# Ordering of the two-deep rotary-embedding scratch on the Vector engine during the Q/K projection blocks

A Trainium2 kernel in raw Bass, reviewed for correctness before it was run.

## The reference

~~~python
import math
import jax, jax.numpy as jnp
from jax import lax
import numpy as np
D_MODEL = 1024
BATCH = 1
SEQ = 256
DEPTH = 2
ATT_HEADS = 8
ATT_QK_DIM = 64
ATT_V_DIM = 2 * ATT_QK_DIM
ATT_QK_WIDTH = ATT_HEADS * 2 * ATT_QK_DIM
ATT_WIDTH = ATT_HEADS * ATT_V_DIM
Q_BLOCK = 128
ROPE_THETA = 10000.0
LAMBDA_STD = 0.1
CONV_WIDTH = D_MODEL
CONV_TAPS = 31
CONV_LN_EPS = 1e-5
RWKV_WIDTH = D_MODEL
RWKV_HEAD_DIM = 64
RWKV_HEADS = RWKV_WIDTH // RWKV_HEAD_DIM
DECAY_LORA = 64
AAA_LORA = 64
GATE_LORA = 128
RWKV_GN_EPS = 64e-5
ATT_IN = 2 * ATT_QK_WIDTH + ATT_WIDTH
CONV_IN = 2 * CONV_WIDTH
RWKV_IN = 3 * RWKV_WIDTH + DECAY_LORA + AAA_LORA + GATE_LORA
N_BRANCH = 3
GATE_IN = N_BRANCH * D_MODEL
C_IN = ATT_IN + CONV_IN + RWKV_IN + GATE_IN
PEER_HEADS = 8
PEER_TOPK = 16
N_KEYS = 128
N_EXPERTS = N_KEYS * N_KEYS
PEER_QUERY_DIM = 256
PEER_HALF = PEER_QUERY_DIM // 2
PEER_CHUNK = 128
NORM_EPS = 1e-6
MAX_POS_OFFSET = 4096
kernel_name = "hybrid_gated_diffattn_conformer_rwkv7_peer"
def rms_norm(x, gain, eps=NORM_EPS):
    xf = x.astype(jnp.float32)
    y = xf * lax.rsqrt(jnp.mean(xf * xf, axis=-1, keepdims=True) + eps)
    return (y * gain.astype(jnp.float32)).astype(x.dtype)
def modulate(h, shift, scale):
    return h * (1.0 + scale[:, None, :]) + shift[:, None, :]
def rope_tables(positions):
    half = ATT_QK_DIM // 2
    inv = ROPE_THETA ** (-jnp.arange(half, dtype=jnp.float32) / half)
    ang = positions.astype(jnp.float32)[..., None] * inv
    return jnp.cos(ang)[:, :, None, None, :], jnp.sin(ang)[:, :, None, None, :]
def apply_rope(t, cos, sin):
    half = t.shape[-1] // 2
    t1 = t[..., :half].astype(jnp.float32)
    t2 = t[..., half:].astype(jnp.float32)
    return jnp.concatenate([t1 * cos - t2 * sin, t2 * cos + t1 * sin], axis=-1).astype(t.dtype)
def diff_attention(q, k, v, lam, lam_init, head_gain):
    B, S, H, _, dk = q.shape
    dv = v.shape[-1]
    n_blocks = S // Q_BLOCK
    scale = dk ** -0.5
    kpos = jnp.arange(S)
    def block(i):
        qb = lax.dynamic_slice_in_dim(q, i * Q_BLOCK, Q_BLOCK, axis=1)
        s = jnp.einsum('bqhcd,bkhcd->bhcqk', qb, k).astype(jnp.float32) * scale
        qpos = i * Q_BLOCK + jnp.arange(Q_BLOCK)
        causal = kpos[None, :] <= qpos[:, None]
        s = jnp.where(causal, s, -jnp.inf)
        p = jax.nn.softmax(s, axis=-1)
        a = p[:, :, 0] - lam * p[:, :, 1]
        return jnp.einsum('bhqk,bkhd->bqhd', a.astype(v.dtype), v)
    o = lax.map(block, jnp.arange(n_blocks))
    o = jnp.moveaxis(o, 0, 1).reshape(B, S, H, dv)
    o = rms_norm(o, head_gain) * (1.0 - lam_init)
    return o.reshape(B, S, H * dv)
def conformer_conv(zc, conv_w, conv_b, ln_g, ln_b, w_o):
    a, g = jnp.split(zc, 2, axis=-1)
    u = a * jax.nn.sigmoid(g)
    y = lax.conv_general_dilated(
        u, conv_w[:, None, :], window_strides=(1,), padding=[(CONV_TAPS - 1, 0)],
        dimension_numbers=('NWC', 'WIO', 'NWC'), feature_group_count=CONV_WIDTH)
    y = (y + conv_b).astype(jnp.float32)
    mu = jnp.mean(y, axis=-1, keepdims=True)
    var = jnp.mean(jnp.square(y - mu), axis=-1, keepdims=True)
    y = (y - mu) * lax.rsqrt(var + CONV_LN_EPS) * ln_g + ln_b
    y = jax.nn.silu(y).astype(zc.dtype)
    return y @ w_o
def rwkv7_time_mix(zr, mu, w0, w2, a0, a2, g2, k_k, k_a, r_k, gn_g, gn_b, w_o):
    B, S, _ = zr.shape
    H, N = RWKV_HEADS, RWKV_HEAD_DIM
    z_prev = jnp.pad(zr, ((0, 0), (1, 0), (0, 0)))[:, :-1]
    z = zr + mu * (z_prev - zr)
    W = RWKV_WIDTH
    r, k, v, zw, za, zg = jnp.split(
        z, [W, 2 * W, 3 * W, 3 * W + DECAY_LORA, 3 * W + DECAY_LORA + AAA_LORA], axis=-1)
    w = -jax.nn.softplus(-(w0 + jnp.tanh(zw) @ w2)) - 0.5
    decay = jnp.exp(-jnp.exp(w.astype(jnp.float32)))
    a = jax.nn.sigmoid(a0 + za @ a2)
    g = jax.nn.sigmoid(zg) @ g2
    hd = lambda t: t.reshape(B, S, H, N)
    r, k, v, a, decay = hd(r), hd(k), hd(v), hd(a), hd(decay)
    kk = k * k_k.reshape(H, N)
    kkf = kk.astype(jnp.float32)
    kkf = kkf / jnp.maximum(jnp.linalg.norm(kkf, axis=-1, keepdims=True), 1e-12)
    k = k * (1.0 + (a - 1.0) * k_a.reshape(H, N))
    f32t = lambda t: jnp.moveaxis(t.astype(jnp.float32), 1, 0)
    xs = (f32t(r), f32t(decay), f32t(k), f32t(v), f32t(-kkf), f32t(kkf * a.astype(jnp.float32)))
    def step(state, inp):
        r_t, w_t, k_t, v_t, a_t, b_t = inp
        sa = jnp.einsum('bhij,bhj->bhi', state, a_t)
        state = (state * w_t[:, :, None, :] + sa[..., :, None] * b_t[:, :, None, :]
                 + v_t[..., :, None] * k_t[:, :, None, :])
        y_t = jnp.einsum('bhij,bhj->bhi', state, r_t)
        return state, y_t
    s0 = jnp.zeros((B, H, N, N), jnp.float32)
    _, y = lax.scan(step, s0, xs)
    y = jnp.moveaxis(y, 0, 1)
    ym = jnp.mean(y, axis=-1, keepdims=True)
    yv = jnp.mean(jnp.square(y - ym), axis=-1, keepdims=True)
    y = (y - ym) * lax.rsqrt(yv + RWKV_GN_EPS) * gn_g.reshape(H, N) + gn_b.reshape(H, N)
    bonus = jnp.sum((r * k * r_k).astype(jnp.float32), axis=-1, keepdims=True) * v.astype(jnp.float32)
    out = ((y + bonus).reshape(B, S, W)).astype(zr.dtype) * g
    return out @ w_o
def peer_ffn(h, w_q, key1, key2, u, v):
    B, S, D = h.shape
    T = B * S
    hf = h.reshape(T, D)
    q = (hf @ w_q).reshape(T, PEER_HEADS, 2, PEER_HALF)
    s1 = jnp.einsum('thd,nd->thn', q[:, :, 0], key1)
    s2 = jnp.einsum('thd,nd->thn', q[:, :, 1], key2)
    v1, i1 = lax.top_k(s1, PEER_TOPK)
    v2, i2 = lax.top_k(s2, PEER_TOPK)
    cand = (v1[..., :, None] + v2[..., None, :]).reshape(T, PEER_HEADS, PEER_TOPK * PEER_TOPK)
    cidx = (i1[..., :, None] * N_KEYS + i2[..., None, :]).reshape(T, PEER_HEADS, PEER_TOPK * PEER_TOPK)
    top, sel = lax.top_k(cand, PEER_TOPK)
    eid = jnp.take_along_axis(cidx, sel, axis=-1)
    gate = jax.nn.softmax(top.astype(jnp.float32), axis=-1).astype(h.dtype)
    nc = T // PEER_CHUNK
    def chunk(args):
        xc, ec, gc = args
        ug = u[ec]
        act = jax.nn.gelu(jnp.einsum('td,thkd->thk', xc, ug), approximate=False)
        return jnp.einsum('thk,thkd->td', gc * act, v[ec])
    out = lax.map(chunk, (hf.reshape(nc, PEER_CHUNK, D),
                          eid.reshape(nc, PEER_CHUNK, PEER_HEADS, PEER_TOPK),
                          gate.reshape(nc, PEER_CHUNK, PEER_HEADS, PEER_TOPK)))
    return out.reshape(B, S, D)
def setup_inputs(seed: int = 0) -> dict:
    key = jax.random.key(seed)
    ks = iter(jax.random.split(key, 64))
    L, D = DEPTH, D_MODEL
    nrm = lambda shape, s: jax.random.normal(next(ks), shape, jnp.float32) * s
    uni = lambda shape, lo, hi: jax.random.uniform(next(ks), shape, jnp.float32, lo, hi)
    x = nrm((BATCH, SEQ, D), 1.0)
    c = nrm((BATCH, D), 1.0)
    offset = jax.random.randint(next(ks), (BATCH, 1), 0, MAX_POS_OFFSET, dtype=jnp.int32)
    positions = (offset + jnp.arange(SEQ, dtype=jnp.int32)[None, :]).astype(jnp.int32)
    return {
        "x": x,
        "c": c,
        "positions": positions,
        "w_ada": nrm((L, D, 6 * D), 0.1 * D ** -0.5),
        "b_ada": nrm((L, 6 * D), 0.01),
        "norm1_g": 1.0 + nrm((L, D), 0.02),
        "w_in": nrm((L, D, C_IN), D ** -0.5),
        "lam_q1": nrm((L, ATT_QK_DIM), LAMBDA_STD),
        "lam_k1": nrm((L, ATT_QK_DIM), LAMBDA_STD),
        "lam_q2": nrm((L, ATT_QK_DIM), LAMBDA_STD),
        "lam_k2": nrm((L, ATT_QK_DIM), LAMBDA_STD),
        "att_head_g": 1.0 + nrm((L, ATT_HEADS, ATT_V_DIM), 0.02),
        "w_att_o": nrm((L, ATT_WIDTH, D), ATT_WIDTH ** -0.5),
        "conv_w": nrm((L, CONV_TAPS, CONV_WIDTH), CONV_TAPS ** -0.5),
        "conv_b": nrm((L, CONV_WIDTH), 0.01),
        "conv_ln_g": 1.0 + nrm((L, CONV_WIDTH), 0.02),
        "conv_ln_b": nrm((L, CONV_WIDTH), 0.01),
        "w_conv_o": nrm((L, CONV_WIDTH, D), CONV_WIDTH ** -0.5),
        "rwkv_mu": uni((L, RWKV_IN), 0.0, 1.0),
        "rwkv_w0": uni((L, RWKV_WIDTH), -5.0, 0.0),
        "rwkv_w2": nrm((L, DECAY_LORA, RWKV_WIDTH), 0.5 * DECAY_LORA ** -0.5),
        "rwkv_a0": nrm((L, RWKV_WIDTH), 0.1),
        "rwkv_a2": nrm((L, AAA_LORA, RWKV_WIDTH), 0.5 * AAA_LORA ** -0.5),
        "rwkv_g2": nrm((L, GATE_LORA, RWKV_WIDTH), GATE_LORA ** -0.5),
        "rwkv_k_k": 0.85 + nrm((L, RWKV_WIDTH), 0.02),
        "rwkv_k_a": 1.0 + nrm((L, RWKV_WIDTH), 0.02),
        "rwkv_r_k": nrm((L, RWKV_HEADS, RWKV_HEAD_DIM), 0.1),
        "rwkv_gn_g": 1.0 + nrm((L, RWKV_WIDTH), 0.02),
        "rwkv_gn_b": nrm((L, RWKV_WIDTH), 0.01),
        "w_rwkv_o": nrm((L, RWKV_WIDTH, D), RWKV_WIDTH ** -0.5),
        "w_out": nrm((L, D, D), D ** -0.5),
        "norm2_g": 1.0 + nrm((L, D), 0.02),
        "peer_w_q": nrm((L, D, PEER_HEADS * PEER_QUERY_DIM), D ** -0.5),
        "peer_key1": nrm((L, N_KEYS, PEER_HALF), PEER_HALF ** -0.5),
        "peer_key2": nrm((L, N_KEYS, PEER_HALF), PEER_HALF ** -0.5),
        "peer_u": nrm((L, N_EXPERTS, D), D ** -0.5),
        "peer_v": nrm((L, N_EXPERTS, D), PEER_HEADS ** -0.5),
        "final_g": 1.0 + nrm((D,), 0.02),
    }
def reference(x, c, positions, w_ada, b_ada, norm1_g, w_in, lam_q1, lam_k1, lam_q2, lam_k2,
              att_head_g, w_att_o, conv_w, conv_b, conv_ln_g, conv_ln_b, w_conv_o,
              rwkv_mu, rwkv_w0, rwkv_w2, rwkv_a0, rwkv_a2, rwkv_g2, rwkv_k_k, rwkv_k_a, rwkv_r_k,
              rwkv_gn_g, rwkv_gn_b, w_rwkv_o, w_out, norm2_g, peer_w_q, peer_key1, peer_key2,
              peer_u, peer_v, final_g):
    B, S, D = x.shape
    cos, sin = rope_tables(positions)
    c_act = jax.nn.silu(c)
    for l in range(DEPTH):
        ada = c_act @ w_ada[l] + b_ada[l]
        sh1, sc1, gt1, sh2, sc2, gt2 = jnp.split(ada, 6, axis=-1)
        h = modulate(rms_norm(x, norm1_g[l]), sh1, sc1)
        z = h @ w_in[l]
        z_att, z_conv, z_rwkv, z_gate = jnp.split(
            z, [ATT_IN, ATT_IN + CONV_IN, ATT_IN + CONV_IN + RWKV_IN], axis=-1)
        q, k, v = jnp.split(z_att, [ATT_QK_WIDTH, 2 * ATT_QK_WIDTH], axis=-1)
        q = apply_rope(q.reshape(B, S, ATT_HEADS, 2, ATT_QK_DIM), cos, sin)
        k = apply_rope(k.reshape(B, S, ATT_HEADS, 2, ATT_QK_DIM), cos, sin)
        v = v.reshape(B, S, ATT_HEADS, ATT_V_DIM)
        lam_init = 0.8 - 0.6 * math.exp(-0.3 * l)
        lam = (jnp.exp(jnp.sum(lam_q1[l].astype(jnp.float32) * lam_k1[l].astype(jnp.float32)))
               - jnp.exp(jnp.sum(lam_q2[l].astype(jnp.float32) * lam_k2[l].astype(jnp.float32)))
               + lam_init)
        y_att = diff_attention(q, k, v, lam, lam_init, att_head_g[l]) @ w_att_o[l]
        y_conv = conformer_conv(z_conv, conv_w[l], conv_b[l], conv_ln_g[l], conv_ln_b[l], w_conv_o[l])
        y_rwkv = rwkv7_time_mix(z_rwkv, rwkv_mu[l], rwkv_w0[l], rwkv_w2[l], rwkv_a0[l], rwkv_a2[l],
                                rwkv_g2[l], rwkv_k_k[l], rwkv_k_a[l], rwkv_r_k[l],
                                rwkv_gn_g[l], rwkv_gn_b[l], w_rwkv_o[l])
        g_att, g_conv, g_rwkv = jnp.split(jax.nn.sigmoid(z_gate), N_BRANCH, axis=-1)
        merged = g_att * y_att + g_conv * y_conv + g_rwkv * y_rwkv
        x = x + (1.0 + gt1[:, None, :]) * (merged @ w_out[l])
        h = modulate(rms_norm(x, norm2_g[l]), sh2, sc2)
        x = x + (1.0 + gt2[:, None, :]) * peer_ffn(h, peer_w_q[l], peer_key1[l], peer_key2[l],
                                                   peer_u[l], peer_v[l])
    return rms_norm(x, final_g)
_drawn_inputs = setup_inputs
def setup_inputs(seed=0):
    import zlib
    import numpy as np
    out = dict(_drawn_inputs(seed))
    spreads = {}
    factors = {'conv_ln_b': 3.239,
     'rwkv_k_k': 3.325,
     'rwkv_gn_g': 2.823,
     'rwkv_gn_b': 3.362,
     'final_g': 2.71}
    for name, (base, spread) in spreads.items():
        noise = np.random.default_rng([zlib.crc32(name.encode()), seed]).standard_normal(out[name].shape)
        drawn = base * np.exp(spread * noise) if base else spread * noise
        out[name] = __import__('jax').numpy.asarray(drawn.astype(out[name].dtype))
    for name, factor in factors.items():
        out[name] = (out[name] * factor).astype(out[name].dtype)
    return out
~~~

## The kernel before

This version failed with a data race:

~~~text
RaceCondition: Single-core race (core 0)
WRITE(region) without proper synchronization with prior op READ(region) which is DVE instruction #288, but this WRITE is only synchronized with DVE instructions through #283.
Prior Instruction I-5597 : DVE TensorTensor wait:S[bank_read1]>=6 out=[dt.float32@region_set+14848:[[32768, 128], [1, 256]]] in=[dt.float32@region_set+26868:[[32768, 128], [1, 256]], dt.float32@region_set+27636:[[32768, 128], [1, 256]]] op=AluOpType.add 
Current Instruction I-5600 : DVE TensorTensor wait:S[block_used]>=48 out=[dt.float32@region_set+26868:[[32768, 128], [1, 512]]] in=[dt.float32@ps_set+1536:[[4096, 128], [1, 512]], dt.float32@cos2_set:[[512, 128], [1, 512]]] op=AluOpType.mult 
~~~

Parts that the change does not touch are left out, as marked.

~~~python
from contextlib import ExitStack
import concourse.bass as bass
from concourse import mybir
import numpy as np
P = 128
T = 256
D = 1024
KD = D // P
TT = T // P
DEPTH = 2
H = 8
RH = 16
HN = 64
TAPS = 31
KEYS = 128
EPS = 1e-6
LN_EPS = 1e-5
GN_EPS = 64e-5
DECAY = float(np.exp(-0.5))
N_ADA, N_Z, N_O = 6 * D // T, 45, 4
ADA = 0
Z = ADA + N_ADA
Z_CONV, Z_RWKV, Z_QK, Z_V, Z_GATE = Z, Z + 8, Z + 21, Z + 29, Z + 33
ATT_O = Z + N_Z
CONV_O = ATT_O + N_O
LORA = CONV_O + N_O
RWKV_O = LORA + 1
W_OUT = RWKV_O + N_O
W_Q = W_OUT + N_O
PEER = W_Q + H * 2 * P // T
CHUNKS = KEYS
BLOCKS = PEER + CHUNKS
SLOTS = 4
BLK = KD * T
PRM = {}
# ... lines 36 to 41 left out
N_PRM = _n
CST = {}
# ... lines 44 to 48 left out
N_CST = _n
LEVELS = 7
GRP = 8
TAPS_AT_CONV, TAPS_AT_RWKV, TAPS_AT_QK, TAPS_AT_V = 4, 13, 3, 6
EARLY = 16
VEC_ROWS = 2
# ... lines 55 to 91 left out
def build(nc, stream, prm_dram, cst_dram, pos_dram, c_dram, fg_dram, x_dram, out_dram):
    F32, F32R, I32, U32 = mybir.dt.float32, mybir.dt.float32r, mybir.dt.int32, mybir.dt.uint32
    ACT, ALU = mybir.ActivationFunctionType, mybir.AluOpType
    X = mybir.AxisListType.X
    with ExitStack() as ctx:
        def sb(name, shape, dt=F32):
            return ctx.enter_context(nc.sbuf_tensor(name, shape, dt))
        def sem(name):
            return ctx.enter_context(nc.semaphore(name))
        region_at = -(-nc.sbuf_base // 32) * 32
        R = sb("region", [P, 32768])
# ... lines 103 to 109 left out
        sin2 = sb("sin2", [P, 2, T])
        fg = sb("fg", [P, KD])
        ada = sb("ada", [P, 48])
        gs = sb("gs", [P, 2, KD])
        gate1 = sb("gate1", [P, 2, KD])
        rstd = sb("rstd", [P, T])
        small = sb("small", [P, 256])
        route = sb("route", [P, 3, T])
        ps = ctx.enter_context(nc.psum_tensor("ps", [P, 8, 512], F32))
        def K(name):
            return cst[:, CST[name][0]:CST[name][1]]
        def V(name, i=None):
            a, b = PRM[name]
            return prm[:, a:b] if i is None else prm[:, a + i:a + i + 1]
        def view(off, *shape):
            n = int(np.prod(shape))
            ap = R[:, off:off + n]
            if len(shape) == 1:
                return ap
            names = "abcd"[:len(shape)]
            return ap.rearrange(f"p ({' '.join(names)}) -> p {' '.join(names)}", **{k: s for k, s in zip(names, shape)})
        ident, ones, head_ones = K("ident"), K("ones"), K("head_ones")
        blk = [ring[:, s, :].rearrange("p (k m) -> p k m", k=KD) for s in range(SLOTS)]
        eps = [cst[:, CST["eps"][0] + i:CST["eps"][0] + i + 1] for i in range(3)]
        gates = view(0, 24, T)
        merged = view(6144, KD, T)
        rw = view(8192, 26, T)
        qk = view(14848, 8, 2, T)
        vtok = view(18944, TT, D)
        upad = view(20992, KD, T + TAPS - 1)
        cy = view(23280, KD, T)
        zraw = view(25328, 2, 2, T + 1)
        glu = view(26356, 2, T)
        ropet = view(26868, 2, 2, 2, T)
        sc = view(25328, 4, T)
        at = view(26352, 2, T)
        atT = view(26864, 2, 2, P)
        sqw = view(28672, KD, T)
        oT = view(14848, KD, T)
        ao = view(30720, KD, T)
        csq = view(28672, KD, T)
        sg, Ls, ga, gg = view(14848, KD, T), view(16896, KD, T), view(18944, KD, T), view(20992, KD, T)
        AR = view(23040, KD, TT, 2, P)
        Bh, Kh = view(27136, KD, T), view(29184, KD, T)
        kkT = view(0, KD, T)
        bonus, yT = view(0, KD, T), view(2048, KD, T)
        rv = view(8192 + 4096, KD, T)
        vt = view(8192, TT, D)
        bt = view(8192 + 2048, D)
        kt = view(8192 + 3072, D)
        Gm = view(14848, GRP, 4, P)
        XY = view(18944, GRP, 2, P)
        Z1 = view(31232, GRP, P)
        Ct = hT[:, 0:4, :].rearrange("p a (b c) -> p (a b) c", b=2)
        rhs_u = hT[:, 4:6, :].rearrange("p a (b c) -> p (a b) c", c=HN)[:, 0:8, :]
        uu = hT[:, 6:8, :].rearrange("p a (b c) -> p (a b) c", c=HN)[:, 0:8, :]
        smid = view(32256, 4, HN)
        sqx = view(0, KD, T)
        q2 = view(0, 16, T)
        scs = view(4096, H, 4, KEYS)
        wk = view(8192, 4, KEYS)
        cand = view(8704, TT, 16, 16)
        cwk = view(9216, TT, 16, 16)
        tv = view(9728, 2 * TT * H, 16)
        ti = view(10240, 2 * TT * H, 16)
        tif = view(10752, 2 * TT * H, 16)
        top = view(11264, TT * H, 16)
        seli = view(11520, TT * H, 16)
        ab = view(11776, 2, T)
        abf = view(12288, 2, T)
        i12 = view(12800, TT, 3, P)
        eq = view(16384, 2, T, 16)
        C = [view(16384 * tt, KEYS, P) for tt in range(TT)]
        hot_at = -(-nc.sbuf_base // 32) * 32
        hot = sb("hot", [P, 2, 8, P])
        act_s = hot[:, 0, :, :].rearrange("p a c -> p (a c)").rearrange("p (n t) -> p n t", n=4)
        act_w = hot[:, 1, :, :].rearrange("p a c -> p (a c)").rearrange("p (n t) -> p n t", n=4)
        def over(at, name, off, *shape, dt=F32R):
            return nc.alloc_sbuf_tensor_at(name, [P, *shape], dt, offset=at + 4 * off)
        def peer(name, off, *shape, dt=F32R):
            return over(region_at, name, off, *shape, dt=dt)
        zh_hi, zh_lo = over(hot_at, "zh_hi", 0, KD, T), peer("zh_lo", 28928, KD, T)
        zw_hi, zw_lo = peer("zw_hi", 0, 3, KD, T), over(ring_at, "zw_lo", 0, SLOTS, KD, T)
        h_hi, h_lo = peer("h_hi", 0, KD, T), peer("h_lo", 2048, KD, T)
        u_hi, u_lo = peer("u_hi", 4096, 2, D), peer("u_lo", 6144, 2, D)
        v_hi, v_lo = peer("v_hi", 8192, 4, D), peer("v_lo", 12288, 4, D)
        w_hi, w_lo = peer("w_hi", 16384, 2, T), peer("w_lo", 16896, 2, T)
        c_row = peer("c_row", 17408, 4, T, dt=F32)
        gates_dram = nc.dram_tensor("gate_rows", (KEYS, P, T), F32, kind="Internal").ap()
        c_row1 = view(4096, D)
        ada_prod = view(5120, 8, D)
        ada_acc = sb("ada_acc", [P, 8])
        stag = sb("stag", [P, 2, 3, 16])
        zero = sb("zero", [P, P])
        landed = [sem(f"block_landed{s}") for s in range(SLOTS)]
        used = sem("block_used")
        bank_read = [sem(f"bank_read{b}") for b in range(4)]
        pe_ch, act_ch, dve_ch, pool_ch = sem("pe_own"), sem("act_own"), sem("dve_own"), sem("pool_own")
        prm_in = sem("prm_landed")
        stage = sem("stage_done")
        names = ("squares", "sumsq", "root", "h_ready", "ada_sum", "zraw_read", "glu_ready", "scores",
                 "scores_read", "masked", "probs", "maps", "maps_T", "maps_T_copied", "att_out", "att_out_copied", "head_root",
                 "lora_mm", "lora_read", "tok_T", "tok_T_copied", "pairs_mm", "pairs_masked", "z1_mm", "z1_copied", "ct_ready",
                 "dxy_mm", "dxy_added", "rhs_mm", "rhs_copied", "u_mm", "u_copied", "y_mm", "y_copied", "s_mm", "s_copied",
                 "key_mm", "key_read", "route_T", "route_copied", "hot_ready", "gates_mm", "gates_copied", "s_ready", "s_gelu",
                 "acc_ready", "red_mm", "kk_root", "zeroed", "lam_sum", "lam_exp", "att_squares", "conv_act", "lora_act",
                 "gn_squares", "ln_squares", "bonus_prod", "rwkv_out", "merged_ready", "normed", "ln_affine", "decay_sums",
                 "decays", "centred", "top_shifted", "top_exp", "route_ready", "staged", "c_silu", "zh_hi", "zh_split", "kk_unit",
                 "kh_ready", "zw_hi", "zw_lo", "row_hot", "pool_steps", "half_stored", "first_stored", "rest_stored", "u_hi",
                 "u_lo", "v_hi", "w_raw", "w_hi", "w_split", "mixed", "h_split")
        S = {n: sem(n) for n in names}
        layer_done, layer_go, seen = sem("layer_done"), sem("layer_go"), sem("layer_seen")
        cst_in, first, stored = sem("cst_landed"), sem("first_steps"), sem("stored")
        c_in = sem("c_landed")
        row_in = [sem(f"gate_row_landed{i}") for i in range(4)]
        cleared = [c_in, *row_in, *landed, used, *bank_read, pe_ch, act_ch, dve_ch, pool_ch, prm_in, stage, *S.values()]
        block = ctx.enter_context(nc.Block())
        def gi(n):
            return n - Z if n < LORA else n - Z - 1
        def bank(n):
            return gi(n) % 4
        def bank_wait(eng, n):
            if gi(n) // 4:
                eng.wait_ge(bank_read[bank(n)], gi(n) // 4)
        def was_read(eng, n):
            eng.wait_ge(bank_read[bank(n)], gi(n) // 4 + 1)
        def pair(n):
            return ps[:, bank(n), :].rearrange("p (a t) -> p a t", a=2)
        def gate_blocks(u, place):
            if place == 0:
                return [Z_GATE + (u if u < 4 else 4 + 2 * (u - 4))]
            return [Z_GATE + 5 + 2 * (u - 4)] if u >= 4 else []
        class Stages:
            def __init__(self, eng):
                self.eng, self.k = eng, 0
            def meet(self):
                self.k += 1
                self.eng.drain().then_inc(stage, 1)
                self.eng.wait_ge(stage, 4 * self.k)
        def layer_end(eng, l, clears=False):
            if not clears:
                eng.drain().then_inc(layer_done, 1)
                eng.wait_ge(layer_go, l + 1)
                eng.sem_inc(seen, 1)
            else:
                eng.drain()
                eng.wait_ge(layer_done, l * 4 + 4)
                eng.sem_inc(seen, 1)
                for s in cleared:
                    eng.sem_clear(s)
                eng.sem_inc(layer_go, 1)
        @block.sync
        def _(sp):
            sp.dma_start(cst[:, :], cst_dram).then_inc(cst_in, 16)
            sp.dma_start(small[:, :].bitcast(I32), pos_dram).then_inc(cst_in, 16)
            sp.dma_start(fg[:, :], fg_dram).then_inc(cst_in, 16)
            sp.dma_start(xT[:, :, :], x_dram).then_inc(cst_in, 16)
            with sp.Fori(0, DEPTH) as l:
                sp.dma_start(prm[:, :], prm_dram[l]).then_inc(prm_in, 16)
                sp.dma_start(c_row1, c_dram).then_inc(c_in, 16)
                for n in range(SLOTS):
                    sp.dma_start(ring[:, n, :], stream[l * BLOCKS + n]).then_inc(landed[n], 16)
                with sp.Fori(1, BLOCKS // SLOTS) as g:
                    for j in range(SLOTS):
                        sp.wait_ge(used, g * SLOTS + (j - SLOTS + 1))
                        sp.dma_start(ring[:, j, :], stream[l * BLOCKS + g * SLOTS + j]).then_inc(landed[j], 16)
                for n in range(BLOCKS // SLOTS * SLOTS, BLOCKS):
                    sp.wait_ge(used, n - SLOTS + 1)
                    sp.dma_start(ring[:, n % SLOTS, :], stream[l * BLOCKS + n]).then_inc(landed[n % SLOTS], 16)
                layer_end(sp, l)
            sp.wait_ge(S["normed"], 1)
            sp.dma_start(out_dram, hT[:, :, :]).then_inc(stored, 16)
            sp.wait_ge(stored, 16)
        @block.tensor
        def _(pe):
            mm = nc.tensor.matmul
            def arrived(n):
                pe.wait_ge(landed[n % SLOTS], 16 * (n // SLOTS + 1))
            def project(n, src, token_major=False):
                arrived(n)
                bank_wait(pe, n)
                w, o = blk[n % SLOTS], pair(n)
                for a in range(2):
                    for k in range(KD):
                        if token_major:
                            ins = mm(o[:, a, :], src[:, k, a * P:(a + 1) * P], w[:, k, :], start=k == 0, stop=k == KD - 1)
                        else:
                            ins = mm(o[:, a, :], w[:, k, a * P:(a + 1) * P], src[:, k, :], start=k == 0, stop=k == KD - 1)
                ins.then_inc(used, 1)
            def project_split(n, token_major=False):
                pe.wait_ge(S["zw_lo"], n - Z + 1)
                bank_wait(pe, n)
                o, wh, wl = pair(n), zw_hi[:, (n - Z) % 3], zw_lo[:, n % SLOTS]
                for a in range(2):
                    cols = slice(a * P, (a + 1) * P)
                    for i, (w, h) in enumerate(((wh, zh_hi), (wl, zh_hi), (wh, zh_lo))):
                        if n == Z and a == 0 and i == 2:
                            pe.wait_ge(S["zh_split"], 1)
                        for k in range(KD):
                            x, y = (h[:, k, cols], w[:, k, :]) if token_major else (w[:, k, cols], h[:, k, :])
                            ins = mm(o[:, a, :], x, y, start=k == 0 and i == 0, stop=k == KD - 1 and i == 2)
                ins.then_inc(used, 1)
            def norm_sum(count):
                pe.wait_ge(S["squares"], count)
                for k in range(KD):
                    ins = mm(ps[:, 4, 0:T], ones, sqx[:, k, :], start=k == 0, stop=k == KD - 1)
                ins.then_inc(S["sumsq"], 1)
            def head_sums(src, w):
                for k in range(KD):
# ... lines 319 to 325 left out
            with pe.Fori(0, DEPTH) as l:
                st = Stages(pe)
                norm_sum(1)
                pe.wait_ge(S["h_ready"], 1)
                pe.wait_ge(S["zh_hi"], 1)
                for n in range(Z, Z_GATE):
                    project_split(n, token_major=n >= Z_V)
                st.meet()
                for u in range(8):
# ... lines 335 to 338 left out
                    for g4 in range(4):
                        rows = slice(32 * g4, 32 * g4 + 32)
                        for half in range(2):
                            ins = mm(ps[:, 4 + g4, 0:nk], qk[rows, b, half, tt * P:(tt + 1) * P], qk[rows, 4 + b, half, 0:nk],
                                     start=half == 0, stop=half == 1)
                    ins.then_inc(S["scores"], 1)
                    for n in gate_blocks(u, 0):
                        project(n, hT)
# ... lines 347 to 482 left out
                norm_sum(2)
                pe.wait_ge(S["h_ready"], 2)
                def key_scores(h):
                    was_read(pe, W_Q + h)
# ... lines 487 to 518 left out
                pe.wait_ge(S["h_split"], 1)
                def scores(c, g=0):
                    pe.wait_ge(S["u_lo"], 4 * g + (c + 1))
                    if c >= 4:
# ... lines 523 to 528 left out
                def mix(c, g=0):
# ... lines 530 to 536 left out
                    ins.then_inc(S["mixed"], 1)
                scores(0)
                scores(1)
                for c in range(2):
                    scores(c + 2)
                    mix(c)
                with pe.Fori(0, CHUNKS // 4 - 1) as g:
                    for c in range(2, 6):
                        scores(c + 2, g)
                        mix(c, g)
                mix(CHUNKS - 2)
# ... lines 548 to 555 left out
        def _(act):
            A = nc.scalar.activation
            def norm_root(count):
                A(sqx, xT[:, :, :], ACT.Square).then_inc(S["squares"], 1)
                act.wait_ge(S["sumsq"], count)
                A(rstd[:, :], ps[:, 4, 0:T], ACT.Sqrt, bias=eps[0], scale=1.0 / D).then_inc(S["root"], 1)
            act.wait_ge(cst_in, 64)
            act.wait_ge(first, 1)
            A(sin2[:, 0, :], sin2[:, 0, :], ACT.Sin)
            A(cos2[:, 0, :], cos2[:, 0, :], ACT.Sin).then_inc(first, 1)
            with act.Fori(0, DEPTH) as l:
# ... lines 567 to 580 left out
                block_hi(Z + 1)
                act.wait_ge(S["h_ready"], 1)
                act.wait_ge(S["zeroed"], 1)
                block_hi(Z + 2)
                for n in range(Z, Z_GATE):
                    if not Z_QK <= n < Z_V:
                        act.wait_ge(used, n + 1)
                    if n < Z_RWKV:
                        i = n - Z_CONV
                        if i >= 2:
                            was_read(act, n - 2)
                        A(glu[:, i % 2, :], pair(n)[:, 1, :], ACT.Sigmoid).then_inc(S["glu_ready"], 1)
                    elif n < Z_QK:
                        i = n - Z_RWKV
                        if i >= 2:
                            act.wait_ge(S["zraw_read"], i - 1)
                        A(zraw[:, i % 2, :, 1:T + 1], pair(n), ACT.Copy).then_inc(bank_read[bank(n)], 1)
                    elif n >= Z_V:
# ... lines 599 to 632 left out
                act.wait_ge(S["red_mm"], 3)
                A(rstd[:, :], ps[:, 4, 0:T], ACT.Sqrt, bias=eps[1], scale=1.0 / D).then_inc(S["root"], 1)
                act.wait_ge(S["ln_affine"], 1)
                A(cy, cy, ACT.Silu).then_inc(S["conv_act"], 1)
# ... lines 637 to 686 left out
                A(Ls, ps[:, 4:8, :].rearrange("p b (a t) -> p (b a) t", a=2), ACT.Sqrt, bias=eps[2], scale=1.0 / HN)\
                    .then_inc(S["root"], 1)
                st.meet()
                norm_root(2)
# ... lines 691 to 761 left out
        def _(dve):
            vec = nc.vector
            def modulate(which, shift, count, gains=None):
                dve.wait_ge(S["root"], count)
                ch.join(vec.reciprocal(rstd[:, :], rstd[:, :]))
                for k in range(KD):
# ... lines 768 to 773 left out
                for k in range(KD):
                    ins = vec.tensor_scalar(hT[:, k, :], hT[:, k, :], ada[:, shift + k:shift + k + 1], None, ALU.add)
                ins.then_inc(S["h_ready"], 1)
            own = sem("dve_first")
            ch = Chain(dve, own)
# ... lines 779 to 781 left out
            ch.join(vec.tensor_copy(ang, small[:, :].bitcast(I32)))
            ch.join(vec.tensor_scalar(ang, ang, K("inv_freq"), None, ALU.mult))
            ch.join(vec.tensor_scalar(turns, ang, float(1.0 / (2 * np.pi)), 12582912.0, ALU.mult, ALU.add))
            ch.join(vec.tensor_scalar(turns, turns, 12582912.0, None, ALU.subtract))
            for part in two_pi_parts():
                ch.join(vec.scalar_tensor_tensor(ang, turns, -part, ang, ALU.mult, ALU.add))
            lim = 3.1415925
            vec.tensor_scalar(sin2[:, 0, :], ang, lim, -lim, ALU.min, ALU.max)
            ch.join(vec.tensor_scalar(cos2[:, 1, :], ang, float(np.pi / 2), None, ALU.add))
            ch.join(vec.tensor_scalar(cos2[:, 0, :], cos2[:, 1, :], lim, -2 * float(np.pi), ALU.is_gt, ALU.mult))
            ch.join(vec.tensor_tensor(cos2[:, 0, :], cos2[:, 0, :], cos2[:, 1, :], ALU.add))
            vec.tensor_scalar(cos2[:, 0, :], cos2[:, 0, :], lim, -lim, ALU.min, ALU.max).then_inc(first, 1)
            dve.wait_ge(first, 2)
            vec.tensor_copy(cos2[:, 1, :], cos2[:, 0, :])
            vec.tensor_scalar(sin2[:, 1, :], sin2[:, 0, :], -1.0, None, ALU.mult).then_inc(first, 1)
            dve.wait_ge(first, 3)
            with dve.Fori(0, DEPTH) as l:
                st, ch = Stages(dve), Chain(dve, dve_ch)
                dve.wait_ge(prm_in, 16)
                lam = V("lam").rearrange("p (a b c) -> p a b c", a=2, b=2)
                prod = small[:, 128:256].rearrange("p (a c) -> p a c", a=2)
                ch.join(vec.tensor_tensor(prod, lam[:, :, 0, :], lam[:, :, 1, :], ALU.mult))
                vec.tensor_reduce(small[:, 100:102], prod, X, ALU.add).then_inc(S["lam_sum"], 1)
                dve.wait_ge(S["c_silu"], 1)
                with dve.Fori(0, N_ADA // SLOTS) as g:
                    for j in range(SLOTS):
                        dve.wait_ge(landed[j], 16 * g + 16)
                        for a in range(2):
                            ins = vec.tensor_tensor_reduce(ada_prod[:, 2 * j + a], ring[:, j, a * D:(a + 1) * D], c_row1, 1.0, 0.0, ALU.mult, ALU.add,
                                                           ada_acc[:, 2 * j + a:2 * j + a + 1])
                        ins.then_inc(used, 1)
                    dve.wait_ge(used, g * SLOTS + SLOTS)
                    vec.tensor_tensor(ada[:, bass.ds(g * 8, 8)], ada_acc[:, :], prm[:, bass.ds(g * 8, 8)], ALU.add)\
                        .then_inc(S["ada_sum"], 1)
                    dve.wait_ge(S["ada_sum"], g + 1)
                for w in range(2):
                    vec.scalar_tensor_tensor(gs[:, w, :], ada[:, 24 * w + 8:24 * w + 16], 1.0, V("norm1_g" if w == 0 else "norm2_g"),
                                             ALU.add, ALU.mult)
                    ins = vec.tensor_scalar(gate1[:, w, :], ada[:, 24 * w + 16:24 * w + 24], 1.0, None, ALU.add)
                ch.join(ins)
                modulate(0, 0, 1)
                dve.wait_ge(S["h_ready"], 1)
                vec.tensor_copy(zh_hi[:, :, :], hT[:, :, :]).then_inc(S["zh_hi"], 1)
                def block_lo(n):
                    if n < Z_GATE:
                        dve.wait_ge(S["zw_hi"], n - Z + 1)
                        vec.tensor_tensor(zw_lo[:, n % SLOTS], blk[n % SLOTS], zw_hi[:, (n - Z) % 3].bitcast(F32), ALU.subtract)\
                            .then_inc(S["zw_lo"], 1)
                block_lo(Z)
                dve.wait_ge(S["zh_hi"], 1)
                vec.tensor_tensor(zh_lo[:, :, :], hT[:, :, :], zh_hi[:, :, :].bitcast(F32), ALU.subtract).then_inc(S["zh_split"], 1)
                block_lo(Z + 1)
                block_lo(Z + 2)
                dve.wait_ge(S["zeroed"], 1)
                lower, upper = range(KD // 2), range(KD // 2, KD)
                work = [(tap, lower) for tap in range(TAPS_AT_CONV)] + [(tap, upper) for tap in range(TAPS_AT_CONV)]
                work += [(tap, half) for tap in range(TAPS_AT_CONV, TAPS) for half in (lower, upper)]
                done = 0
                def taps(n):
                    nonlocal done
                    for tap, tiles_ in work[done:done + n]:
                        for k in tiles_:
                            if tap == 0:
                                ins = vec.tensor_scalar(cy[:, k, :], upad[:, k, 0:T], V("conv_w", k), V("conv_b", k), ALU.mult, ALU.add)
                            else:
                                ins = vec.scalar_tensor_tensor(cy[:, k, :], upad[:, k, tap:tap + T], V("conv_w", tap * KD + k),
                                                               cy[:, k, :], ALU.mult, ALU.add)
                        ch.join(ins)
                    done += n
                def of(n, i, parts):
                    return n * (i + 1) // parts - n * i // parts
                for i in range(8):
                    n = Z_CONV + i
                    dve.wait_ge(S["glu_ready"], i + 1)
                    vec.tensor_tensor(upad[:, i, TAPS - 1:], pair(n)[:, 0, :], glu[:, i % 2, :], ALU.mult)\
                        .then_inc(bank_read[bank(n)], 1)
                    block_lo(n + 3)
                    if i == 3:
                        for m in range(4):
                            was_read(dve, Z_CONV + m)
                    if 3 <= i < 7:
                        taps(of(TAPS_AT_CONV, i - 3, 4))
                for m in range(4, 8):
                    was_read(dve, Z_CONV + m)
                for i in range(13):
                    n = Z_RWKV + i
                    was_read(dve, n)
                    z = zraw[:, i % 2, :, :]
                    out = rw[:, 2 * i:2 * i + 2, :]
                    ch.sent(vec.tensor_tensor(out, z[:, :, 0:T], z[:, :, 1:T + 1], ALU.subtract))
                    block_lo(n + 3)
                    ch.settle()
                    for a in range(2):
                        ins = vec.scalar_tensor_tensor(out[:, a, :], out[:, a, :], V("mu", 2 * i + a), z[:, a, 1:T + 1], ALU.mult, ALU.add)
                    ins.then_inc(S["zraw_read"], 1)
                    taps(of(TAPS_AT_RWKV, i, 13))
                def rope_add(i):
                    was_read(dve, Z_QK + i)
                    t = ropet[:, i % 2, :, :, :]
                    vec.tensor_tensor(qk[:, i, 0, :], t[:, 0, 0, :], t[:, 1, 1, :], ALU.add)
                    vec.tensor_tensor(qk[:, i, 1, :], t[:, 0, 1, :], t[:, 1, 0, :], ALU.add)
                for i in range(8):
                    n = Z_QK + i
                    dve.wait_ge(used, n + 1)
                    vec.tensor_tensor(ropet[:, i % 2, 0, :, :], pair(n), cos2[:, :, :], ALU.mult)
                    vec.tensor_tensor(ropet[:, i % 2, 1, :, :], pair(n), sin2[:, :, :], ALU.mult).then_inc(bank_read[bank(n)], 1)
                    block_lo(n + 3)
                    if i:
                        rope_add(i - 1)
                    taps(of(TAPS_AT_QK, i, 8))
                rope_add(7)
                taps(TAPS_AT_V)
                st.meet()
                vec.tensor_scalar(small[:, 110:118], V("att_g"), V("lam_init", 1), None, ALU.mult)
                ch.join(vec.tensor_tensor(small[:, 104:105], small[:, 103:104], small[:, 102:103], ALU.subtract))
                ch.join(vec.tensor_tensor(small[:, 104:105], small[:, 104:105], V("lam_init", 0), ALU.subtract))
                done_in_z = done
                for u in range(8):
                    tt, b = u // 4, u % 4
                    nk = P * (tt + 1)
                    mask = K("causal")[:, P:] if tt == 0 else K("causal")
                    dve.wait_ge(S["scores"], u + 1)
                    if u:
                        dve.wait_ge(S["maps"], u)
                    for g4 in range(4):
                        ins = vec.scalar_tensor_tensor(sc[:, g4, 0:nk], ps[:, 4 + g4, 0:nk], 0.125, mask, ALU.mult, ALU.add)
                    ins.then_inc(S["scores_read"], 1)
                    dve.wait_ge(S["scores_read"], u + 1)
                    vec.tensor_reduce(small[:, 0:4], sc[:, :, 0:nk], X, ALU.max, negate=True).then_inc(S["masked"], 1)
                    left = of(2 * TAPS - done_in_z, u, 8)
                    taps(left // 2)
                    dve.wait_ge(S["probs"], u + 1)
                    ch.join(vec.reciprocal(small[:, 12:16], small[:, 8:12]))
                    sl = small[:, 12:16].rearrange("p (a b) -> p a b", b=2)
                    ch.join(vec.tensor_scalar(sl[:, :, 1], sl[:, :, 1], small[:, 104:105], None, ALU.mult))
                    if u:
                        dve.wait_ge(S["maps_T"], u)
                    for j in range(2):
                        ins = vec.tensor_scalar(at[:, j, 0:nk], sc[:, 2 * j, 0:nk], small[:, 12 + 2 * j:13 + 2 * j], None, ALU.mult)
                    ch.join(ins)
                    for j in range(2):
                        ins = vec.scalar_tensor_tensor(at[:, j, 0:nk], sc[:, 2 * j + 1, 0:nk], small[:, 13 + 2 * j:14 + 2 * j],
                                                       at[:, j, 0:nk], ALU.mult, ALU.add)
                    ins.then_inc(S["maps"], 1)
                    taps(left - left // 2)
                st.meet()
                dve.wait_ge(S["head_root"], 1)
                ch.join(vec.reciprocal(sqw, sqw))
                for h in range(H):
                    ins = vec.scalar_tensor_tensor(oT[:, h, :], ao[:, h, :], small[:, 110 + h:111 + h], sqw[:, h, :], ALU.mult, ALU.mult)
                ch.join(ins)
                st.meet()
                dve.wait_ge(S["red_mm"], 2)
                for k in range(KD):
                    ins = vec.scalar_tensor_tensor(cy[:, k, :], ps[:, 4, 0:T], -1.0 / D, cy[:, k, :], ALU.mult, ALU.add)
                ch.join(ins)
                vec.tensor_tensor(csq, cy, cy, ALU.mult).then_inc(S["ln_squares"], 1)
                for i in range(4):
                    n = ATT_O + i
                    dve.wait_ge(used, n + 1)
                    vec.tensor_tensor(merged[:, 2 * i:2 * i + 2, :], pair(n), gates[:, 2 * i:2 * i + 2, :], ALU.mult)\
                        .then_inc(bank_read[bank(n)], 1)
                dve.wait_ge(S["root"], 2)
                ch.join(vec.reciprocal(rstd[:, :], rstd[:, :]))
                for k in range(KD):
                    ins = vec.tensor_tensor(cy[:, k, :], cy[:, k, :], rstd[:, :], ALU.mult)
                ch.join(ins)
                for k in range(KD):
                    ins = vec.tensor_scalar(cy[:, k, :], cy[:, k, :], V("ln_g", k), V("ln_b", k), ALU.mult, ALU.add)
                ins.then_inc(S["ln_affine"], 1)
                for i in range(4):
                    n = CONV_O + i
                    t = csq[:, 2 * i:2 * i + 2, :]
                    dve.wait_ge(used, n + 1)
                    if i == 0:
                        was_read(dve, ATT_O + 3)
                    vec.tensor_tensor(t, pair(n), gates[:, 8 + 2 * i:10 + 2 * i, :], ALU.mult).then_inc(bank_read[bank(n)], 1)
                    was_read(dve, n)
                    ins = vec.tensor_tensor(merged[:, 2 * i:2 * i + 2, :], merged[:, 2 * i:2 * i + 2, :], t, ALU.add)
                ch.join(ins)
                st.meet()
                kk, rk, kv = rw[:, 8:16, :], rw[:, 0:8, :], rw[:, 16:24, :]
                for k in range(KD):
                    ins = vec.tensor_scalar(kkT[:, k, :], kk[:, k, :], V("k_k", k), None, ALU.mult)
                ch.join(ins)
                ch.join(vec.tensor_tensor(yT, kkT, kkT, ALU.mult))
                for m in range(4):
                    dve.wait_ge(S["lora_read"], m + 1)
                    for k in (2 * m, 2 * m + 1):
                        vec.tensor_tensor_scan(Ls[:, k, :], K("scan_keep"), sg[:, k, :], 0.0, ALU.mult, ALU.add)
                        ins = vec.tensor_scalar(Kh[:, k, :], ga[:, k, :], 1.0, V("k_a", k), ALU.subtract, ALU.mult)
                ch.join(ins)
                st.meet()
                Lt = Ls.rearrange("p k (t q) -> p (k t) q", t=TT)
                mid = small[:, 16:32]
                ch.join(vec.tensor_copy(mid, Lt[:, :, HN - 1]))
                ch.join(vec.tensor_tensor(Lt, Lt, mid.rearrange("p (a o) -> p a o", o=1).broadcast_to([P, 16, P]), ALU.subtract))
                m2, end = mid.rearrange("p (k t) -> p k t", t=TT), Lt.rearrange("p (k t) q -> p k t q", t=TT)
                vec.tensor_tensor(small[:, 56:64], end[:, :, 0, P - 1], m2[:, :, 1], ALU.add)
                vec.tensor_tensor(sg, Ls, sg, ALU.subtract).then_inc(S["decay_sums"], 1)
                ch.join(vec.scalar_tensor_tensor(kk, Kh, 1.0, kk, ALU.add, ALU.mult))
                dve.wait_ge(S["kk_root"], 1)
                ch.join(vec.tensor_scalar(yT, yT, 1e-12, None, ALU.max))
                ch.join(vec.reciprocal(yT, yT))
                vec.tensor_tensor(kkT, kkT, yT, ALU.mult).then_inc(S["kk_unit"], 1)
# ... lines 987 to 1042 left out
                vec.scalar_tensor_tensor(yT, banks, -1.0 / HN, yT, ALU.mult, ALU.add).then_inc(S["centred"], 1)
                dve.wait_ge(S["root"], 3)
                ch.join(vec.reciprocal(Ls, Ls))
                ch.join(vec.tensor_tensor(yT, yT, Ls, ALU.mult))
# ... lines 1047 to 1199 left out
        def _(pool):
            gp = nc.gpsimd
            with pool.Fori(0, DEPTH) as l:
                st = Stages(pool)
                pool.wait_ge(S["h_ready"], 1)
                gp.memset(zraw[:, :, :, 0:1], 0.0)
                gp.memset(upad[:, :, 0:TAPS - 1], 0.0).then_inc(S["zeroed"], 1)
# ... lines 1207 to 1243 left out
def lay_out(inputs):
    f = lambda n: np.asarray(inputs[n])
    L = DEPTH
# ... lines 1247 to 1298 left out
def kernel(**inputs):
# ... lines 1300 to 1303 left out
    args = [nc.dram_tensor(f"in_{n}", a.shape, mybir.dt.from_np(a.dtype), kind="ExternalInput").ap() for n, a in arrays.items()]
    out = nc.dram_tensor("out", (P, KD, T), mybir.dt.float32, kind="ExternalOutput").ap()
# ... lines 1306 to 1309 left out
~~~

## The change

The Q/K projection writes each block's cosine and sine products into one half of the double-buffered `ropet`, and the adds that form `qk` run one trip later so that they do not stall the queue. The change gives those adds a semaphore, `rope_added`. From the third trip on, the Vector engine waits until the adds that read the same half two blocks earlier have finished. The semaphore belongs to `names`, so it is cleared with the others at the end of each layer.

~~~diff
--- before.py
+++ after.py
@@ -206,9 +206,9 @@
         bank_read = [sem(f"bank_read{b}") for b in range(4)]
         pe_ch, act_ch, dve_ch, pool_ch = sem("pe_own"), sem("act_own"), sem("dve_own"), sem("pool_own")
         prm_in = sem("prm_landed")
         stage = sem("stage_done")
-        names = ("squares", "sumsq", "root", "h_ready", "ada_sum", "zraw_read", "glu_ready", "scores",
+        names = ("squares", "sumsq", "root", "h_ready", "ada_sum", "zraw_read", "glu_ready", "rope_added", "scores",
                  "scores_read", "masked", "probs", "maps", "maps_T", "maps_T_copied", "att_out", "att_out_copied", "head_root",
                  "lora_mm", "lora_read", "tok_T", "tok_T_copied", "pairs_mm", "pairs_masked", "z1_mm", "z1_copied", "ct_ready",
                  "dxy_mm", "dxy_added", "rhs_mm", "rhs_copied", "u_mm", "u_copied", "y_mm", "y_copied", "s_mm", "s_copied",
                  "key_mm", "key_read", "route_T", "route_copied", "hot_ready", "gates_mm", "gates_copied", "s_ready", "s_gelu",
@@ -878,12 +878,14 @@
                 def rope_add(i):
                     was_read(dve, Z_QK + i)
                     t = ropet[:, i % 2, :, :, :]
                     vec.tensor_tensor(qk[:, i, 0, :], t[:, 0, 0, :], t[:, 1, 1, :], ALU.add)
-                    vec.tensor_tensor(qk[:, i, 1, :], t[:, 0, 1, :], t[:, 1, 0, :], ALU.add)
+                    vec.tensor_tensor(qk[:, i, 1, :], t[:, 0, 1, :], t[:, 1, 0, :], ALU.add).then_inc(S["rope_added"], 1)
                 for i in range(8):
                     n = Z_QK + i
                     dve.wait_ge(used, n + 1)
+                    if i >= 2:
+                        dve.wait_ge(S["rope_added"], i - 1)
                     vec.tensor_tensor(ropet[:, i % 2, 0, :, :], pair(n), cos2[:, :, :], ALU.mult)
                     vec.tensor_tensor(ropet[:, i % 2, 1, :, :], pair(n), sin2[:, :, :], ALU.mult).then_inc(bank_read[bank(n)], 1)
                     block_lo(n + 3)
                     if i:
~~~

## The check

The check is the build for the chip, then a run in the instruction-level simulator with its race detector on. The run must end, and the outputs must be finite and agree with the reference within bounds. The ways it can end:

A. it passes
B. a data race: two accesses to the same memory (SBUF, PSUM or DRAM) that nothing orders, a PSUM bank conflict among them
C. a semaphore race: a wait that different increments can meet, or an increment or clear that is not ordered with a wait and can change what the wait sees
D. deadlock or hang: instructions wait on each other for ever, whether the build finds the cycle, the simulator stops, or the run times out
E. NaN or inf turns up in an output or on the way
F. wrong values: finite, but they differ from the reference by more than the check allows
G. a read of memory that was never written or still holds another tile's data, or an access out of bounds
H. the build refuses the kernel: no space, an operand or instruction that the hardware rules do not allow, or a check of the builder such as low-precision accumulation
I. the chip stops the program with an error

## The review, before the run

**The reported race.** `ropet[:, i % 2]` is written in trip i and read by `rope_add(i)`, which is issued in trip i+1 (the last one after the loop). It is overwritten in trip i+2.
- The old overwrite at i=2 waited only on `used`. The last Vector wait before it was `was_read(dve, Z_QK)`, which covers trip 0's sine product (#283) but not the add #288.
- `taps(of(TAPS_AT_QK, i, 8))` is empty for i=0 and 1 (3·1//8 = 3·2//8 = 0), so no `join` closed the gap.
- The Trainium skill's page on VectorE says that the pipeline drain between Vector instructions does not stand in for a semaphore.

**The new wait.** `rope_add(i-2)` is issued in trip i-1 and is the (i-1)th increment, and trip i waits for `rope_added >= i - 1`.
- At i=2 the count needed is 1, already issued; at i=7 it is 6, also issued. No wait runs ahead of its increment.
- The increment sits on the second add. The detector's "through #283" accounting is in order, so it covers the first add too.
- Both products follow the wait. Only the Vector engine increments or waits on this semaphore.
- `cleared` includes `*S.values()`, so layer 1 starts at zero.

**Read and found safe.**
- `rope_add` reads after write: `was_read(dve, Z_QK + i)` follows the sine product's `bank_read` increment.
- `zraw` and `glu` reuse: guarded by `zraw_read` and `was_read(act, n - 2)`.
- `sc`, `at`, `atT` over `zraw`, `glu`, `ropet`: `st.meet()` drains four engines first.
- Attention loop: `sc` and `small[:, 12:16]` are guarded by `maps`, `at` by `maps_T`, and the reduction by `scores_read`.
- `csq` as scratch in the conv output: the Vector engine waits for `root` 2, after the PE sums in `red_mm` 3.
- Layout: `ropet` ends at 28916 and `zh_lo` begins at 28928. `zw_hi` covers 0..6144, and `gates` is filled only after the meeting.
- Dtypes and numerics are untouched. One more semaphore keeps the total below the 256 on the core, of which some are reserved.

**The rest of the Z stage, which the earlier stop hid.** PE runs `for n in range(Z, Z_GATE)`, which is 33 blocks. Each starts with `pe.wait_ge(S["zw_lo"], n - Z + 1)`, so block Z+32 needs 33 increments. `block_lo` on the Vector engine supplies them:

| Place | Blocks | Count |
|---|---|---|
| Before the loops | Z to Z+2 | 3 |
| Conv loop, 8 trips of `block_lo(n + 3)` | Z+3 to Z+10 | 8 |
| RWKV loop, 13 trips | Z+11 to Z+23 | 13 |
| QK loop, 8 trips | Z+24 to Z+31 | 8 |

The total is 32. The lookahead of three from the last QK block, Z+28, reaches Z+31. There are four V blocks, Z+29 to Z+32, and the Vector engine has no V loop. After `rope_add(7)` come only `taps(TAPS_AT_V)` and `st.meet()`. The Vector code from the layer's start to that meeting is shown in full. The guard `if n < Z_GATE` never fires for these calls.

With 32 increments, PE stops at Z+32 and `used` stays at 56. ACT waits for `used` 57 in its V branch. The Vector engine, and Pool if it has reached the meeting, have drained and wait for `stage` to reach 4, which needs PE and ACT. SP cannot refill the ring past what `used` allows. Nothing visible breaks this cycle.

The old race was raised at block Z+23 (`block_used>=48`), before this point, so that report does not show the last block being served. Only left-out Pool or ACT code could make the 33rd increment. Pool could do the subtraction, but a second engine on this counter would need its own ordering against the Vector increments, and nothing shown hints at it.

**Least trust:** the `zw_lo` count for the final V block. After that come the hidden later stages, which may hold further same-engine races.

Chances: A 19%, B 13%, C 2%, D 57%, E 1%, F 4%, G 2%, H 1%, I 1%.

Forecast: D.

## The result

The version deadlocked.

~~~text
DeadlockException: Deadlock detected!
simulate(): machine quiescent with 9 timeline(s) still parked — deadlock:
  core 0 I-1798: parked on SemWait { wait: SyncWait { sync_type: semaphore, id: 190, ant_name: Some("zw_lo"), wait_mode: sem_ge_imm, wait_value: Some(33), wait_reg: None }, receive_overhead_ns: 12 }
  core 0 I-4605: parked on SemWait { wait: SyncWait { sync_type: semaphore, id: 104, ant_name: Some("block_used"), wait_mode: sem_ge_imm, wait_value: Some(57), wait_reg: None }, receive_overhead_ns: 8 }
  core 0 I-4606: parked on DeviceAcquire { device: Engine { engine: Activation, component: WAIT_STAGE }, role: OTHER, parts: DeviceParts { mask: 65535, mode: 0 } }
  core 0 I-5703: parked on SemWait { wait: SyncWait { sync_type: semaphore, id: 114, ant_name: Some("stage_done"), wait_mode: sem_ge_imm, wait_value: Some(4), wait_reg: None }, receive_overhead_ns: 7 }
  core 0 I-5704: parked on DeviceAcquire { device: Engine { engine: DVE, component: WAIT_STAGE }, role: OTHER, parts: DeviceParts { mask: 65535, mode: 0 } }
  core 0 I-5706: parked on DeviceAcquire { device: Engine { engine: DVE, component: WAIT_STAGE }, role: OTHER, parts: DeviceParts { mask: 65535, mode: 0 } }
  core 0 I-5708: parked on DeviceAcquire { device: Engine { engine: DVE, component: WAIT_STAGE }, role: OTHER, parts: DeviceParts { mask: 65535, mode: 0 } }
  core 0 I-7185: parked on SemWait { wait: SyncWait { sync_type: semaphore, id: 114, ant_name: Some("stage_done"), wait_mode: sem_ge_imm, wait_value: Some(4), wait_reg: None }, receive_overhead_ns: 8 }
  core 0 I-7538: parked on SemWait { wait: SyncWait { sync_type: semaphore, id: 104, ant_name: Some("block_used"), wait_mode: sem_ge_reg, wait_value: None, wait_reg: Some("SP_tmp_115") }, receive_overhead_ns: 0 }
  The program has branches, so an instruction said to be still to come may never run.
  Core 0: PL is stuck at I-7185 (Drain, just after kernel.py:1208): stage_done (Sem114) is 2 and must be >= 4. ACT I-4606 (Drain, just before kernel.py:612) would add 1, but comes 1 instruction after I-4605, where ACT is stuck; 43 more instructions would add to it.
  Core 0: SP is stuck at I-7538 (FusedRegOps, just before kernel.py:275): block_used (Sem104) is 56 and must be >= 57. PE I-249 (Matmult, kernel.py:310) adds 1 on each pass of its loop, and PE is stuck in that loop at I-1798; 85 more instructions would add to it.
[cut]
~~~

## The repair

A later version passed the same check. Against the failing version:

~~~diff
--- before.py
+++ after.py
@@ -886,19 +886,21 @@
                     if i >= 2:
                         dve.wait_ge(S["rope_added"], i - 1)
                     vec.tensor_tensor(ropet[:, i % 2, 0, :, :], pair(n), cos2[:, :, :], ALU.mult)
                     vec.tensor_tensor(ropet[:, i % 2, 1, :, :], pair(n), sin2[:, :, :], ALU.mult).then_inc(bank_read[bank(n)], 1)
                     block_lo(n + 3)
                     if i:
                         rope_add(i - 1)
                     taps(of(TAPS_AT_QK, i, 8))
                 rope_add(7)
-                taps(TAPS_AT_V)
+                taps(2)
+                block_lo(Z_GATE - 1)
+                taps(TAPS_AT_V - 2)
                 st.meet()
                 vec.tensor_scalar(small[:, 110:118], V("att_g"), V("lam_init", 1), None, ALU.mult)
                 ch.join(vec.tensor_tensor(small[:, 104:105], small[:, 103:104], small[:, 102:103], ALU.subtract))
                 ch.join(vec.tensor_tensor(small[:, 104:105], small[:, 104:105], V("lam_init", 0), ALU.subtract))
                 done_in_z = done
                 for u in range(8):
                     tt, b = u // 4, u % 4
                     nk = P * (tt + 1)
                     mask = K("causal")[:, P:] if tt == 0 else K("causal")
~~~

## Why

The fault is a count that ends one short, in lines that the change does not touch. `N_ADA` is 6·1024/256 = 24, so `Z` is 24 and `Z_GATE` is 57.

**What PE needs.** PE runs `for n in range(Z, Z_GATE)`, which is blocks 24 to 56, or 33 blocks. Each starts with `pe.wait_ge(S["zw_lo"], n - Z + 1)`, so block 56 asks for 33.

**What the Vector engine gives.** The only `zw_lo` increment shown is in `block_lo`. Three calls come before the loops. The conv loop makes 8, the RWKV loop 13 and the QK loop 8, each as `block_lo(n + 3)`. The last is called with n = `Z_QK` + 7 = 52 and reaches block 55. The total is 32. Block 56 is the fourth V block, and no Vector loop runs over the V blocks. After `rope_add(7)` come only `taps(TAPS_AT_V)` and `st.meet()`.

**Order of the stop.**
- PE is inside its projection loop, before its first `st.meet()`, parked at I-1798 on `zw_lo` >= 33.
- The Vector engine has passed every `block_lo` shown and is at its first `st.meet()`. Any `zw_lo` increment it could still make comes after that meeting.
- ACT is still in its own loop over n. For a V block it runs `act.wait_ge(used, n + 1)`, and at n = 56 that is the 57 of I-4605. The increment it lacks is PE's for block 56, after I-1798. ACT's drain, I-4606, comes one instruction later.
- `stage_done` is 2 and must be 4. The Vector engine and Pool have added theirs; PE and ACT have not.
- SP waits for `block_used` 57 before it reloads a slot (n − 3 = 57, so block 60). It is a victim: block 56 was admitted to the ring at `used` 53.

So PE waits for the Vector engine, which waits at the meeting for PE.

**The `rope_added` lines are not the cause.** They cure the race reported before: the run went past that overwrite, and the passing version keeps them. The earlier program had the same count of 32. It stopped at `block_used`>=48, the QK trip with n = 47 (i = 2), before block 56 could matter. That it would have stopped here too follows from the count; not run.

**The repair.** `block_lo(Z_GATE - 1)` makes the 33rd increment before the meeting. It is a cure: it performs the missing subtraction, so `zw_lo` holds the low part of block 56 when PE multiplies by it.
- Its wait for `zw_hi` >= 33 can be met. The code that makes that high part is left out, but the repair changes only these Vector lines and the version passed, so the 33rd `zw_hi` increment comes without `used` 57.
- Slot 56 % 4 = 0 last held block 52. The QK trip i = 7 has already waited for `used` 53, so PE is done with that slot.

Splitting `taps(TAPS_AT_V)` into `taps(2)` and `taps(TAPS_AT_V - 2)` still does 6 entries, so `done_in_z` is unchanged. By the counts, the split has nothing to do with the deadlock; a single call beside `block_lo(Z_GATE - 1)` should serve as well, not run. Lowering PE's wait instead would let it read a slot in which `block_lo` has not put block 56's low part; not run.

## On a chip

Yes, it would hang on a chip too: the wait for 33 is met by nothing that can still run, so the execute would end in a timeout. This rests on the counts in the code and on the Trainium skill's page on debugging hangs, which names unsatisfiable semaphore waits as a cause of kernel hangs; the chip itself was not run.

## The review in hindsight

The review was right in cause and letter. The deciding step was to leave the changed lines, once their counts closed, and add up `block_lo` over all three loops against the 33 waits in PE's loop. The result, "With 32 increments, PE stops at Z+32 and `used` stays at 56", is what the tool reported, as are ACT's 57 and the meeting's 4.

It also saw that the earlier race was raised at block Z+23, so that run gave no evidence about block Z+32.

One real flaw lies in the support for the race. The review leans on the Trainium skill's page on VectorE, but what that page measures is a read after a write on the same engine, while `ropet` is a write after a read. The race report itself was the better ground. This did not affect the forecast.

## What to carry to other kernels

When a repair removes the first error, recount every semaphore of the stage beyond the point where the earlier run stopped, because that run showed nothing about what comes later. For a producer that works a fixed number of blocks ahead inside loops, add up prologue and trips and compare the sum with the consumer's last wait; a guard against running past the end does not show that the end is reached. Where the consumer covers more kinds of block than the producer has loops, look for the tail calls that serve the rest, ahead of the next barrier.
